# A change to a kernel

A Trainium2 kernel in raw Bass. Each change is traced through the code before it is run; then its result is given, and at the end why.

## The inputs

From the reference program:

~~~python
D_MODEL = 1024
BATCH = 1
SEQ = 1024
DEPTH = 1
DEC_BATCH = 8
DEC_SEQ = 4
PAST_LEN = 1024
PAGE_SIZE = 128
N_HEADS = 8
HEAD_DIM = 64
N_KV_HEADS = 2
GROUP = N_HEADS // N_KV_HEADS
NSA_WIDTH = N_HEADS * HEAD_DIM
KV_WIDTH = N_KV_HEADS * HEAD_DIM
CMP_LEN = 32
CMP_STRIDE = 16
CMP_HIDDEN = 128
SLC_BLK = 64
TOP_N = 16
WINDOW = 512
Q_BLOCK = 128
ROPE_THETA = 10000.0
ATTN_SCALE = HEAD_DIM ** -0.5
FORCE_BONUS = 1e4
NEG_INF = -1e30
GMLP_WIDTH = 512
GMLP_GROUPS = 8
GMLP_GROUP_DIM = GMLP_WIDTH // GMLP_GROUPS
GMLP_CHUNK = 128
N_MEM = 256
CROSS_HEADS = 4
CROSS_HEAD_DIM = D_MODEL // CROSS_HEADS
CROSS_SCALE = CROSS_HEAD_DIM ** -0.5
D_FF = -(-8 * D_MODEL // (3 * 256)) * 256
NORM_EPS = 1e-6
IN_SIZES = (NSA_WIDTH, KV_WIDTH, KV_WIDTH, KV_WIDTH, KV_WIDTH, KV_WIDTH, KV_WIDTH, N_HEADS * 3,
            GMLP_WIDTH, GMLP_WIDTH, D_MODEL, D_MODEL)
IN_WIDTH = sum(IN_SIZES)
IN_SPLITS = tuple(sum(IN_SIZES[:i + 1]) for i in range(len(IN_SIZES) - 1))
~~~

The reference program's inputs, by name, type and shape:

~~~text
x_prompt: float32 [1, 1024, 1024]
x_sample: float32 [8, 4, 1024]
mem_prompt: float32 [1, 256, 1024]
cache_cmp_k: float32 [1, 80, 128, 2, 64]
cache_cmp_v: float32 [1, 80, 128, 2, 64]
cache_slc_k: float32 [1, 80, 128, 2, 64]
cache_slc_v: float32 [1, 80, 128, 2, 64]
page_table: int32 [8, 8]
state_win_k: float32 [1, 8, 512, 2, 64]
state_win_v: float32 [1, 8, 512, 2, 64]
cache_mem_k: float32 [1, 8, 256, 4, 256]
cache_mem_v: float32 [1, 8, 256, 4, 256]
g_mix: float32 [1, 1024]
w_in: float32 [1, 1024, 4376]
cmp_pe: float32 [1, 2, 32, 64]
cmp_w1: float32 [1, 2, 32, 64, 128]
cmp_w2: float32 [1, 2, 128, 64]
gmlp_ln_g: float32 [1, 512]
gmlp_ln_b: float32 [1, 512]
gmlp_ws: float32 [1, 8, 128, 128]
gmlp_bs: float32 [1, 8, 128]
w_branch_a: float32 [1, 512, 1024]
w_branch_b: float32 [1, 512, 1024]
w_out: float32 [1, 1024, 1024]
g_cross: float32 [1, 1024]
g_mem: float32 [1, 1024]
w_cq: float32 [1, 1024, 1024]
w_ck: float32 [1, 1024, 1024]
w_cv: float32 [1, 1024, 1024]
w_co: float32 [1, 1024, 1024]
g_ffn: float32 [1, 1024]
w_gate: float32 [1, 1024, 2816]
w_up: float32 [1, 1024, 2816]
w_down: float32 [1, 2816, 1024]
g_final: float32 [1024]
~~~

## The kernel

This version passes the check below. Parts that the changes do not touch are left out, as marked.

~~~python
from contextlib import ExitStack, nullcontext
import numpy as np
import concourse.bass as bass
from concourse import mybir
ALU = mybir.AluOpType
ACT = mybir.ActivationFunctionType
F32 = mybir.dt.float32
F32R = mybir.dt.float32r
I32 = mybir.dt.int32
X = mybir.AxisListType.X
P = 128
D = 1024
KD = D // P
NP = 1024
NB = 8
NS = 4
TS = NB * NS
T = NP + TS
NT = NP // P
CH = 3
C = T // CH
HD = 64
G = 4
CMP = 63
SRC = NB + 1
PAIRS = 512
PAGES = 8
N_POOL = 80
WIN = 512
NM = 256
# ... lines 31 to 33 left out
NEG = -1e30
# ... lines 35 to 49 left out
    causal = np.concatenate([np.zeros((P, NP - P), np.float32), diag], axis=1)
# ... lines 51 to 85 left out
class Chain:
    def __init__(self, eng, sem):
        self.eng, self.sem, self.n = eng, sem, 0
    def __call__(self, ins):
        self.n += 1
        ins.then_inc(self.sem, 1)
        self.eng.wait_ge(self.sem, self.n)
class SplitStream:
    def __init__(self, sb, sem, ctx, name, depth, sets, rounds_on_act=False, loads=2, later=False, raw=None):
        self.sets, self.rounds_on_act, self.loads = sets, rounds_on_act, loads
        self.raw = sb(ctx, f"{name}_raw", [P, 2, depth, P]) if raw is None else raw
        self.w_hi, self.w_lo = [None, None], [None, None]
        if not later:
            self.place_halves(sb, ctx, name, depth)
        self.w_in = [sem(f"{name}_w{s}") for s in range(2)]
        self.rounded, self.split, self.passed, self.done, self.freed = (
            sem(f"{name}_{x}") for x in ("rounded", "split", "passed", "done", "freed"))
    def load_tile(self, sp, it, step, m, copies):
        sp.wait_ge(self.split, step * it + (m + 1))
        for dst, src in copies:
# ... lines 106 to 140 left out
        last = first + tiles - 2
# ... lines 142 to 175 left out
    def multiply(self, pe, first, tiles, groups, ready=None):
# ... lines 177 to 179 left out
    def place_halves(self, sb, ctx, name, depth, slots=(0, 1)):
# ... lines 181 to 188 left out
    def take_tile(self, eng, it, step, m, use, n=0):
# ... lines 190 to 204 left out
def products(ps, hi, lo, depth=KD):
    return lambda b, c: [(ps[b][:, 0:C], 0, [(hi[:, k, cols(c)], lo[:, k, cols(c)]) for k in range(depth)])]
def flat(x):
    return x.rearrange("p a t -> p (a t)")
# ... lines 209 to 213 left out
    at = b * PAGES + q * half
# ... lines 215 to 227 left out
BOTH = 2 * CMP
# ... lines 229 to 231 left out
    def __init__(self, sem):
        self.table_in, self.rows_in, self.scaled, self.turned, self.kept = (sem(f"mem_{x}") for x in ("table", "rows", "scaled", "turned", "kept"))
        self.squared, self.rooted, self.inverted = (sem(f"mem_{x}") for x in ("squared", "rooted", "inverted"))
        self.done, self.key_kept, self.full, self.row_kept, self.stored = (sem(f"mem_{x}") for x in ("done", "key_kept", "full", "row_kept", "stored"))
        self.key_w_in, self.w_in = [sem(f"mem_key_w{n}") for n in range(4)], [sem(f"mem_w{h}") for h in range(2)]
    def place(self, spare):
        self.normed, self.rows, self.keys = (flat(spare[:, n:n + 2, :])[:, 0:2 * D] for n in (0, 4, 6))
        self.normed, self.keys = (x.rearrange("p (k c) -> p k c", k=KD) for x in (self.normed, self.keys))
# ... lines 240 to 255 left out
    def __init__(self, sem, sb, ctx):
        self.ws, self.tril = sb(ctx, "ws", [P, 8, P]), sb(ctx, "tril", [P, P])
        self.lane, self.bias = sb(ctx, "lane", [TS, 8, TS]), sb(ctx, "bias", [P, 4, P])
        self.ln_g, self.ln_b = sb(ctx, "ln_g", [P, 512]), sb(ctx, "ln_b", [P, 512])
        self.loaded, self.ws_in = sem("gm_loaded"), sem("gm_ws_in")
# ... lines 261 to 270 left out
    def __init__(self, sem, sb, ctx, mem):
        self.mem = mem
        self.home = sb(ctx, "hid", [P, 2 * 2 * SRC * CMP])
        self.kv = self.home[:, 0:12 * P].rearrange("p (s n c) -> p s n c", s=2, n=6)
        self.gv = self.home[0:TS, 12 * P:12 * P + 512]
        self.kv_out, self.gv_out = [sem(f"kv_out{s}") for s in range(2)], sem("gv_out")
        self.count = [0, 0]
# ... lines 278 to 284 left out
    def __init__(self, nc, sem, ctx):
        self.causal, self.hidden = (ctx.enter_context(nc.sbuf_tensor(name, shape, F32, side="right"))
                                    for name, shape in (("causal", [P, NP]), ("hidden", [P, NT, CMP])))
        self.loaded = sem("mask_in")
# ... lines 289 to 295 left out
    def __init__(self, sem, name, src, hi, lo, gain=None):
        self.src, self.hi, self.lo, self.gain = src, hi, lo, gain
        self.rounded, self.split = sem(f"{name}_x_rounded"), sem(f"{name}_x_split")
# ... lines 299 to 314 left out
    def __init__(self, sem, name, xT, hi, lo, gain, ones, eps, scratch, sq):
        super().__init__(sem, name, [xT[:, k] for k in range(KD)], hi, lo, gain)
        self.xT, self.ones, self.eps = xT, ones, eps
        self.part, self.root = (scratch[:, C * CH * a:C * CH * (a + 1)].rearrange("p (k t) -> p k t", t=C) for a in range(2))
        self.sq = sq
        self.cleared, self.squares, self.spread, self.rooted, self.ready = (
            sem(f"{name}_{x}") for x in ("cleared", "squares", "spread", "rooted", "ready"))
# ... lines 322 to 348 left out
    at = slice(n * P, (n + 1) * P)
# ... lines 350 to 355 left out
def build(nc, i, o):
    with ExitStack() as top, nc.allow_non_contiguous_dma(reason="small tables"):
        taken = []
        def sem(name):
            taken.append(nc.alloc_semaphore(name))
            return taken[-1]
# ... lines 362 to 365 left out
        def sb(ctx, name, shape, dt=F32):
            return ctx.enter_context(nc.sbuf_tensor(name, shape, dt))
        def sb_right(ctx, name, shape, dt=F32):
            return ctx.enter_context(nc.sbuf_tensor(name, shape, dt, side="right"))
        def banks(ctx, n):
            return [ctx.enter_context(nc.psum_tensor(f"bank{k}_{nc.next_id()}", [P, 512], F32)) for k in range(n)]
        ident = sb(top, "ident", [P, P])
# ... lines 373 to 381 left out
        with ExitStack() as mid:
            qk = sb(mid, "qk", [P, 10, T])
            wide = mid.enter_context(ExitStack())
            tail = mid.enter_context(ExitStack())
            with ExitStack() as mix:
                uv = sb(mix, "uv", [P, 8, T])
                with ExitStack() as early:
                    mem = Memory(sem)
                    with ExitStack() as first:
                        gr = first.enter_context(nc.sbuf_tensor("gr", [P, T], F32, side="right"))
                        xT = first.enter_context(nc.sbuf_tensor("x_first", [P, KD, T], F32, side="right"))
                        with ExitStack() as parts:
                            hi, lo = halved(parts, "mix")
                            mem.place(xT)
                            project(nc, i, sem, sb, banks, xT, x_kept, hi, lo, qk, uv, gr, gate_kept, ident, ones, eps, gains, G_MIX, mem)
                        vtok = sb(mix, "vtok", [P, NT, 2, P])
                        gates = sb(mix, "gates", [P, NT + 1, 24])
                        ck = sb(mix, "ck", [P, SRC, CMP])
                        cv = sb(mix, "cv", [CMP, SRC, P])
                        table = sb(mix, "table", [1, NB * PAGES], I32)
                        both = sb(mix, "ck_both", [P, BOTH]), sb(mix, "cv_both", [P, P])
                        w1 = sb(early, "w1", [P, 2, 16, P])
                        pe_in = sb(early, "pe_in", [P, 2, 16])
                        mem.w = sb(early, "mem_w", [P, 2, KD, 512])
                        key_pages = [mem.w[:, b // 4].rearrange("p k c -> p (k c)").rearrange("p (b j c) -> p b j c", b=4, j=4)[:, b % 4] for b in range(NB)]
                        page_in = [[[sem(f"page_in{k}_{b}_{q}") for q in range(2)] for b in range(NB)] for k in range(2)]
                        rows_out = RowStores(sem, sb, early, mem)
                        with ExitStack() as parts:
                            tables = RowTables(sem, sb, parts)
                            rope(nc, i, sem, sb, banks, qk, ident, eps, gains[:, G_MEM], mem, tables, rows_out.home[:])
# ... lines 412 to 425 stand in the diff
                        attend_sample(nc, i, o, sem, sb, banks, qk, uv, vtok, gates, ck, cv, oT, ident, table, keys, key_in, st, both)
                    clear_semaphores()
# ... lines 428 to 430 left out
                    merge(nc, i, sem, sb, banks, st, oT, uv, qk, hi, lo, gate_kept, to_out)
            xT = sb(mid, "xT", [P, KD, T])
            with ExitStack() as held:
# ... lines 434 to 436 left out
                with ExitStack() as parts:
                    late = LateNorm(sem, "cq", xT, hi, lo, gains[:, G_CROSS], ones, eps, flat(qk[:, 8:10, :]), sb(parts, "cq_sq", [P, C])[:])
# ... lines 439 to 464 left out
        ps = banks(ctx, 6)
        tp = banks(ctx, 2)
# ... lines 467 to 480 left out
        x_stored, sigmoid_done, chain = sem("x_stored"), sem("sigmoid_done"), sem("mix_chain")
# ... lines 482 to 695 left out
        done, sin_done, cos_done = sem("roped"), sem("rope_sin"), sem("rope_cos")
# ... lines 697 to 765 left out
def rows_and_gmlp(nc, i, o, sem, sb, banks, gT, qk, uv, vtok, gates, ident, table, w1, pe_in, mem, mk_kept, tables, rows_out, key_pages, page_in):
    with ExitStack() as ctx:
        ws, tril, lane, bias, ln_g, ln_b, loaded, ws_in = (
            tables.ws, tables.tril, tables.lane, tables.bias, tables.ln_g, tables.ln_b, tables.loaded, tables.ws_in)
# ... lines 770 to 782 left out
        copied, v_kept, v_rooted, var_ready, chain, vn_ready, s_used = (
            sem(f"rw_{x}") for x in ("copied", "v_kept", "rooted", "var", "chain", "vn", "s_used"))
        gates_done, gv_copied = sem("gates_done"), sem("gv_copied")
        cmp_in = sem("cmp_in")
        after = []
# ... lines 788 to 794 left out
        with nc.Block() as block:
# ... lines 796 to 932 left out
            def _(dve):
# ... lines 934 to 960 left out
                def spatial(t):
# ... lines 962 to 964 left out
                    if t < NT:
                        dve.tensor_tensor(sp_t[:, s], y, bias[:], ALU.add).then_inc(s_used, 1)
                    else:
                        dve.tensor_tensor(sp_t[:, s, :, 0:TS].rearrange("p a (b i) -> p a b i", b=NB),
                                          y[:, :, 0:TS].rearrange("p a (b i) -> p a b i", b=NB),
                                          bias[:, :, 0:NS].unsqueeze(2).to_broadcast([P, 4, NB, NS]), ALU.add).then_inc(s_used, 1)
                    dve.wait_ge(s_used, t + 1)
                    dve.tensor_tensor(uv[:, 0:4, at(t)], sp_t[:, s, :, 0:r], uv[:, 0:4, at(t)], ALU.mult)
                dve.wait_ge(loaded, 16 * 5)
                dve.wait_ge(lane_full, 1)
                dve.tensor_tensor(wlane[:].rearrange("p g (b i) -> p g b i", b=NB),
                                  mem_ps[1][0:TS, 0:8 * NS].rearrange("p (g i) -> p g i", g=8).unsqueeze(2).to_broadcast([TS, 8, NB, NS]),
                                  lane[:].rearrange("p g (b i) -> p g b i", b=NB), ALU.mult).then_inc(lane_kept, 1)
                layer_norm(0)
                for t in range(NT + 1):
# ... lines 980 to 986 stand in the diff
        hid = rows_out.home[:].rearrange("p (k h n) -> p k h n", k=2, h=2)
        first_pairs = sb(ctx, "pairs", [P, 2, 5, 8, PAIRS // 8])
        pairs = [flat(uv[:, 4:8, :])[:, 0:2 * 4 * PAIRS].rearrange("p (h b j c) -> p h b j c", h=2, b=4, j=8), first_pairs[:]]
        value_pages = sb(ctx, "pages", [P, NB, 4, 2 * P])
        pages = [key_pages, [value_pages[:, b] for b in range(NB)]]
        ps = banks(ctx, 8)
        turned = [sem(f"pair_turned{a}") for a in range(2)]
# ... lines 994 to 1000 stand in the diff
            return range(b0, min(b1, NB))
        first_turn = [0]
# ... lines 1003 to 1009 left out
        with nc.Block() as block:
# ... lines 1011 to 1013 left out
            def _(sp):
# ... lines 1015 to 1017 left out
                rows_out.wait_memory(sp)
# ... lines 1019 to 1022 left out
            def _(pool):
                for b in range(4, NB):
                    gather(pool, mybir.EngineType.Pool, 0, b, 1)
                rows_out.wait_memory(pool)
                for b in range(NB):
                    gather(pool, mybir.EngineType.Pool, 1, b, 1)
                pool.memset(cv_both[:], 0.0)
                pool.memset(ck_both[:], 0.0).then_inc(cleared, 1)
# ... lines 1031 to 1037 stand in the diff
                    k = CMP_STEPS[s][0]
                    b, q = paged(s)[n], first_turn[s] + n
                    for half in range(2):
                        pe.wait_ge(page_in[k][b][half], 8 * PAGES)
# ... lines 1042 to 1047 left out
                def output(s):
# ... lines 1049 to 1057 left out
                    else:
                        for b in range(b0, b1):
                            for h in range(2):
                                at = P * ((b - b0) % 4) + HD * h
                                last = pe.matmul(ps[6 + (b - b0) // 4][0:CMP, at:at + HD], hid[:, 1, h, b * CMP:(b + 1) * CMP], w2[:, 1],
                                                 start=True, stop=True, skip_group_check=True)
                    last.then_inc(out_done, 1)
                for n in range(4):
                    turn(0, n)
                for s, (k, n) in enumerate(CMP_STEPS):
                    b0, b1 = CMP_HALF[n]
# ... lines 1069 to 1074 stand in the diff
                        if s == 2 and h == 0:
                            pe.wait_ge(out_kept, 1)
                        for j in range(16):
                            if n == 0 and h == 0:
                                bias = pe.matmul(ps[7 - k][:, 0:1], w1[:, k, j], pe_in[:, k, j:j + 1], start=j == 0, stop=j == 15)
                                if j == 15:
                                    bias.then_inc(bias_sum, 1)
# ... lines 1082 to 1094 left out
            def keep(eng, a, copy, s, which):
                k, n = CMP_STEPS[s]
                for m in which:
                    if s >= 2:
                        eng.wait_ge(summed, 2 * (s - 1))
                    if m < len(paged(s)):
                        q = first_turn[s] + m
                        eng.wait_ge(turned[a], q + 1)
                        src = [ps[2 * a + q % 2][HD * h:HD * h + HD, :].rearrange("p (c j) -> p j c", j=8) for h in range(2)]
                    else:
                        src = [qk[HD * h:HD * h + HD, 4 + k, 0:NP].rearrange("p (c j a) -> p a j c", j=8, a=2)[:, a] for h in range(2)]
# ... lines 1106 to 1111 left out
            def _(act):
                def gelu(s, h):
# ... lines 1114 to 1116 left out
                    act.activation(hid[:, k, h, b0 * CMP:b1 * CMP], ps[4 + h][:, 0:(b1 - b0) * CMP],
                                   ACT.Gelu_apprx_tanh, bias=pe_sum[:, k:k + 1]).then_inc(gelu_done, 1)
                keep(act, 0, act.copy, 0, range(4))
                rows_out.wait_rows(act)
                for s in range(4):
                    n = len(sources(s + 1)) if s < 3 else 0
# ... lines 1123 to 1128 stand in the diff
            @block.vector
            def _(dve):
                def keep_out(s):
# ... lines 1132 to 1134 left out
                    if k == 0:
                        dve.tensor_copy(ck[:, b0:b1, :].rearrange("p b n -> p (b n)"), ps[6 + n][:, 0:(b1 - b0) * CMP]).then_inc(out_kept, 1)
                        return
                    for m in range(b0, b1, 4):
                        e = min(m + 4, b1)
                        dve.tensor_copy(cv[:, m:e, :].rearrange("p b c -> p (b c)"), ps[6 + (m - b0) // 4][0:CMP, 0:(e - m) * P]).then_inc(out_kept, 1)
                keep(dve, 1, dve.tensor_copy, 0, range(4))
                for s in range(4):
                    n = len(sources(s + 1)) if s < 3 else 0
                    keep(dve, 1, dve.tensor_copy, s + 1, range(0, min(n, 3))) if n else None
                    if s in (0, 2):
# ... lines 1146 to 1156 stand in the diff
        window = sb(ctx, "window", [P, 5 * P])
        cs = sb(ctx, "cs", [P, 2, 8, CMP])
        kept_probs = sb(ctx, "probs", [P, RING - 1, 2, NP])
        probs = [kept_probs[:, 0], kept_probs[:, 1], kept_probs[:, 2], flat(qk[:, 4:6, :])[:, 0:2 * NP].rearrange("p (h c) -> p h c", h=2)]
        turned = flat(uv[:, 4:8, :])[:, 0:32 * P].rearrange("p (u h b c) -> p u h b c", u=2, h=2, b=8)
        c_turned = sb(ctx, "c_turned", [BOTH, 2, G, P])
        low = sb(ctx, "low", [P, 4, 2])
        total = sb(ctx, "total", [P, 4, 2])
        factor = sb(ctx, "factor", [P, 4, 2])
        cmx = sb(ctx, "cmx", [P, 2, 8])
        ctotal = sb(ctx, "ctotal", [P, 2, 8])
        s_banks = banks(ctx, 4)
        tp = banks(ctx, 2)
        out = banks(ctx, 2)
        ck_both, cv_both = both[0], both[1][0:BOTH]
        window_in, cv_in, win_out = sem("window_in"), sem("at_cv_both"), sem("win_out")
        score, lowered, expd, divided, normed, pt, pv, out_kept, chain = (
            sem(f"at_{x}") for x in ("score", "lowered", "exp", "divided", "normed", "pt", "pv", "out_kept", "chain"))
        kept = [sem(f"at_kept{k}") for k in range(2)]
        c_low, c_shift, c_exp, c_factor, c_normed = (sem(f"at_c_{x}") for x in ("low", "shift", "exp", "factor", "normed"))
        units = [(t, n // 2, ("sel", "win")[n % 2]) if n >= 0 else (t, None, "cmp") for t in range(NT) for n in range(-1, 8)]
# ... lines 1178 to 1183 stand in the diff
            n = blocks(u) * P
            return [(0, 8 * CMP)] if units[u][2] == "cmp" else [(c, min(512, n - c)) for c in range(0, n, 512)]
        def groups(u):
            nb = blocks(u)
            if units[u][2] == "cmp":
                return [(None, 0, G)]
            return [(h, b, min(b + 4, nb)) for h in range(2) for b in range(0, nb, 4)]
        first_piece, first_low, first_group = [0], [0], [0]
# ... lines 1192 to 1198 left out
        with nc.Block() as block:
# ... lines 1200 to 1211 left out
            def _(pool):
                def shift(t):
                    pool.wait_ge(c_low, t + 1)
                    pool.tensor_tensor(cs[:, t % 2], cs[:, t % 2], cmx[:, t % 2].unsqueeze(2).to_broadcast([P, 8, CMP]), ALU.subtract).then_inc(c_shift, 1)
                def norm_cmp(t):
                    pool.wait_ge(c_factor, t + 1)
                    pool.tensor_tensor(cs[:, t % 2], cs[:, t % 2], ctotal[:, t % 2].unsqueeze(2).to_broadcast([P, 8, CMP]), ALU.mult).then_inc(c_normed, 1)
                def norm(u):
                    t, g, kind = units[u]
                    n = blocks(u) * P
                    pool.wait_ge(divided, plain(u) + 1)
                    for h in range(2):
# ... lines 1224 to 1232 stand in the diff
                        else:
                            norm(u + 1)
                    if u + 3 < len(units) and units[u + 3][2] == "cmp":
                        shift(units[u + 3][0])
            @block.tensor
            def _(pe):
                def scores(u):
# ... lines 1240 to 1242 left out
                    for n, (c, w) in enumerate(pieces(u)):
                        piece = first_piece[u] + n
                        if piece >= 2:
                            pe.wait_ge(lowered, lows_to(piece - 2))
# ... lines 1247 to 1250 left out
                        else:
                            tile = 6 if kind == "sel" else 8
                            for h in range(2):
                                at = slice(HD * h, HD * h + HD)
                                last = pe.matmul(s[h][:, 0:w], qk[at, g, qt], qk[at, tile, k0 + c:k0 + c + w], start=True, stop=True,
                                                 tile_position=(HD * h, 0))
                        last.then_inc(score, 1)
                def turn(u, half):
                    t, _, kind = units[u]
                    for n, (h, b0, b1) in enumerate(groups(u)):
                        if n // 2 != half:
                            continue
                        q = first_group[u] + n
                        if kind == "cmp":
                            pe.wait_ge(c_normed, t + 1)
                        else:
                            pe.wait_ge(normed, 2 * plain(u) + h + 1)
                        if q >= 2:
                            pe.wait_ge(kept[q % 2], q // 2)
# ... lines 1270 to 1279 stand in the diff
                    if kind == "cmp":
                        return
                    o_ps = out[g % 2]
                    for q in range(first_group[u + 1] - 2, first_group[u + 1]):
                        pe.wait_ge(kept[q % 2], q // 2 + 1)
                    if kind == "sel":
                        if u == 1:
                            pe.wait_ge(cv_in, 32)
                        if t or g >= 2:
                            pe.wait_ge(out_kept, G * t + g - 1)
                        pe.matmul(o_ps[:, 0:P], cv_both[:], c_turned[:, t % 2, g], start=True, stop=False, skip_group_check=True)
                    k0 = 0 if kind == "sel" else max(t - 4, 0)
                    for b in range(blocks(u)):
                        for h in range(2):
                            last = pe.matmul(o_ps[HD * h:HD * h + HD, 0:P], vtok[:, k0 + b, int(kind == "win"), HD * h:HD * h + HD],
# ... lines 1295 to 1305 stand in the diff
                        values(u - 1)
                values(len(units) - 1)
            def keep(eng, copy, which, u, half):
                for n, (h, b0, b1) in enumerate(groups(u)):
                    q = first_group[u] + n
                    if q % 2 != which or n // 2 != half:
                        continue
                    eng.wait_ge(pt, q + 1)
# ... lines 1314 to 1326 left out
            def _(act):
                def exp(u):
                    t, _, kind = units[u]
                    if kind == "cmp":
                        act.wait_ge(c_shift, t + 1)
                        flat_cs = cs[:, t % 2].rearrange("p h n -> p (h n)")
                        act.activation(flat_cs, flat_cs, ACT.Exp).then_inc(c_exp, 1)
                        return
                    n = blocks(u) * P
                    for h in range(2):
                        act.wait_ge(lowered, first_low[u + 1] - 1 + h)
                        pr = probs[u % RING][:, h, 0:n]
                        act.activation(pr, pr, ACT.Exp, bias=low[:, u % 4, h:h + 1], scale=-1.0,
                                       accum_out=total[:, u % 4, h:h + 1]).then_inc(expd, 1)
                def keep_out(u):
# ... lines 1342 to 1352 stand in the diff
                        keep_out(u - 1)
                keep_out(len(units) - 1)
            @block.vector
            def _(dve):
                ch = Chain(dve, chain)
                def lower(u, half):
                    t, _, kind = units[u]
                    if half >= len(pieces(u)):
                        return
# ... lines 1362 to 1368 stand in the diff
                        dve.wait_ge(lowered, first_low[u + 1])
                        ch(dve.tensor_reduce(cmx[:, t % 2], cs[:, t % 2], X, ALU.max))
                        dve.tensor_scalar(cmx[:, t % 2], cmx[:, t % 2], NEG / 10, None, ALU.max).then_inc(c_low, 1)
                        return
                    n = blocks(u) * P
# ... lines 1374 to 1381 stand in the diff
                        if half > 0:
                            dve.wait_ge(lowered, first_low[u] + 2 * half - 1 + h)
                        dve.tensor_tensor_reduce(probs[u % RING][:, h, c:c + w], s_banks[2 * ((first_piece[u] + half) % 2) + h][:, 0:w],
                                                 mask[:, c:c + w], -1.0, 3e38 if half == 0 else low[:, u % 4, h:h + 1],
                                                 ALU.add, ALU.min, low[:, u % 4, h:h + 1]).then_inc(lowered, 1)
                def divide(u):
                    t, _, kind = units[u]
                    if kind == "cmp":
                        s = t % 2
                        dve.wait_ge(c_exp, t + 1)
                        ch(dve.tensor_reduce(ctotal[:, s], cs[:, s], X, ALU.add))
                        ch(dve.tensor_scalar(ctotal[:, s], ctotal[:, s], 1e-30, None, ALU.max))
                        ch(dve.reciprocal(ctotal[:, s], ctotal[:, s]))
                        gate = gates[:, t, :].rearrange("p (h g j) -> p g h j", h=2, g=4)[:, :, :, 0]
                        by_group = ctotal[:, s].rearrange("p (g h) -> p g h", g=4)
                        dve.tensor_tensor(by_group, by_group, gate, ALU.mult).then_inc(c_factor, 1)
# ... lines 1398 to 1414 stand in the diff
    W_AT, S_AT = 0, 1020
    CMPC, ROWG, SC0, SC1 = 0, 128, 176, 208
    with ExitStack() as ctx:
        spare = flat(uv[:, 4:8, :])
        own_value = sb(ctx, "own_value", [P, 12, P])
        values = [x.rearrange("p (j c) -> p j c", j=12) for x in (
            spare[:, 0:12 * P], spare[:, 12 * P:24 * P], vtok[:].rearrange("p t s c -> p (t s c)")[:, 0:12 * P])]
        values += [own_value[:]] + [keys[:, b] for b in range(4)]
        probs = [qk[:, 4:6, :].rearrange("p a t -> p (a t)"), sb(ctx, "probs_s", [P, SEL0 + NP])[:]]
# ... lines 1424 to 1427 left out
        small, same = both
# ... lines 1429 to 1442 left out
        tp = banks(ctx, 2)
        out, misc = banks(ctx, 2)
        LOWC, SUMC, INVC, LEAST, PICK = range(5)
        LOW = {"win": 5, "sel": 6}
        SUM = {"win": 7, "sel": 8}
        INV = {"win": 9, "sel": 10}
        loaded, zeroed, q_ready, masks_set, drop_set, drop_ready = (
            sem(f"sa_{x}") for x in ("loaded", "zeroed", "q", "masks", "drop_set", "drop"))
        c_score, c_low, c_exp, c_norm, by_block, summed = (sem(f"sa_c_{x}") for x in ("score", "low", "exp", "norm", "block", "sum"))
        block_kept, score, lowered, expd, normed, pv, row_kept, chain = (
            sem(f"sa_{x}") for x in ("block_kept", "score", "lowered", "exp", "normed", "pv", "row_kept", "chain"))
# ... lines 1454 to 1456 left out
        units = [("key", n) for n in range(9)] + [("cmp", 0)] + [("key", n) for n in range(9, 24)]
# ... lines 1458 to 1529 left out
                def scores(grp):
                    for n in range(12 * grp + 10, 12 * grp + 12):
                        after("key", n)
                    if grp:
                        pe.wait_ge(lowered, 3)
                    for m in range(5):
                        for bb in range(4):
                            b = 4 * grp + bb
                            k = keys[:, b].rearrange("p j c -> p (j c)")
                            new_k = slice(NP + NS * b, NP + NS * b + NS)
                            at, rhs = ((S_AT + NS, k[:, 0:512]), (S_AT + NS + 512, k[:, 512:1024]), (W_AT, k[:, 1024:1536]),
                                       (W_AT + WIN, qk[:, 8, new_k]), (S_AT, qk[:, 6, new_k]))[m]
                            last = pe.matmul(wide[32 * bb:32 * bb + 32, at:at + rhs.shape[-1]], q_rows[:, b, :], rhs, start=True, stop=True,
                                             skip_group_check=True, tile_position=(0, 32 * bb))
                    last.then_inc(score, 1)
# ... lines 1545 to 1631 left out
                def exp(grp, kind):
                    at, n = span(kind)
                    act.wait_ge(lowered, 3 * grp + (1 if kind == "win" else 3))
                    p = probs[grp][:, at:at + n]
                    act.activation(p, p, ACT.Exp, bias=one[:, LOW[kind], grp:grp + 1], scale=-1.0,
                                   accum_out=one[:, SUM[kind], grp:grp + 1]).then_inc(expd, 1)
# ... lines 1638 to 1691 left out
                def lower(grp, part):
                    if part == 0:
                        dve.wait_ge(score, grp + 1)
                        dve.wait_ge(masks_set, 5)
                    elif part == 1:
                        dve.wait_ge(drop_set, grp + 1)
                    else:
                        dve.wait_ge(lowered, 3 * grp + 2)
                    kind = "win" if part == 0 else "sel"
                    at, src, n, mask = ((WIN0, W_AT, WIN + NS, mask_w[:]), (SEL0 - NS, S_AT, NS + 512, mask_s[grp][:, 0:NS + 512]),
                                        (SEL0 + 512, S_AT + NS + 512, 512, mask_s[grp][:, NS + 512:NS + NP]))[part]
                    low = one[:, LOW[kind], grp:grp + 1]
                    dve.tensor_tensor_reduce(probs[grp][:, at:at + n], wide[:, src:src + n], mask, -1.0, low if part == 2 else 3e38,
                                             ALU.add, ALU.min, low).then_inc(lowered, 1)
# ... lines 1706 to 1732 left out
        ps = banks(ctx, 6)
        parts = Parts(sem, "ab", [oT[:, k] for k in range(4)] + [uv[:, k] for k in range(4)], hi, lo)
        sg_used, chain = sem("ab_sg_used"), sem("ab_chain")
# ... lines 1736 to 1795 left out
def add_product(nc, name, sem, banks, w, st, m0, parts, done_chunks, xT, late, next_copies, x_kept=None):
# ... lines 1797 to 1799 left out
        ps = banks(ctx, 6)
# ... lines 1801 to 1864 left out
        ps = banks(ctx, 6)
# ... lines 1866 to 1912 left out
        ps = [psum[:, b // 2, 512 * (b % 2):512 * (b % 2) + 512] for b in range(6)]
        sums = [psum[:, 3, 512 * b:512 * b + 512] for b in range(2)]
        gain_in, turned, squared, rooted, divided, done = (sem(f"y_{x}") for x in ("gain", "turned", "squared", "rooted", "divided", "done"))
# ... lines 1916 to 1922 left out
        silu, chain = sem("ff_silu"), sem("ff_chain")
        plan, at = [], m0
# ... lines 1925 to 2088 left out
    units = [(t, h) for t in range(NT) for h in range(4)]
    N, AHEAD = len(units), 3
    with ExitStack() as ctx:
        probs = sb(ctx, "cprobs", [P, 4, NM])
        turned = sb(ctx, "cturned", [P, 2, NM])
        top_, total, one_over = (sb(ctx, f"cp_{x}", [P, 4]) for x in ("top", "total", "one_over"))
        s_banks = banks(ctx, 4)
        tp = banks(ctx, 2)
        out = banks(ctx, 2)
        score, peak, expd, divided, normed, pt, pt_kept, pv, out_kept = (
            sem(f"cp_{x}") for x in ("score", "peak", "exp", "divided", "normed", "pt", "pt_kept", "pv", "out"))
# ... lines 2100 to 2106 left out
                def scores(u):
                    t, h = units[u]
                    if u >= 4:
                        pe.wait_ge(expd, u - 3)
                    for k in range(2):
                        last = pe.matmul(s_banks[u % 4][:, 0:NM], qk[:, 2 * h + k, t * P:(t + 1) * P], mkT[:, 2 * h + k, :], start=k == 0, stop=k == 1)
                    last.then_inc(score, 1)
# ... lines 2114 to 2147 left out
                def exp(u):
                    act.wait_ge(peak, u + 1)
                    if u >= 4:
                        act.wait_ge(pt, u - 3)
                    act.activation(probs[:, u % 4], s_banks[u % 4][:, 0:NM], ACT.Exp, bias=top_[:, u % 4:u % 4 + 1],
                                   accum_out=total[:, u % 4:u % 4 + 1]).then_inc(expd, 1)
# ... lines 2154 to 2169 left out
                def divide(u):
                    dve.wait_ge(expd, u + 1)
                    if u >= 4:
                        dve.wait_ge(normed, u - 3)
                    dve.reciprocal(one_over[:, u % 4:u % 4 + 1], total[:, u % 4:u % 4 + 1]).then_inc(divided, 1)
# ... lines 2175 to 2196 left out
        probs = sb(ctx, "cs_probs", [P, 2, NM])
        turned = sb(ctx, "cs_turned", [P, 2, 2, P])
        one = sb(ctx, "cs_one", [P, 2, 4])
        tp = banks(ctx, 4)
        sc = banks(ctx, 2)
        out = banks(ctx, 2)
        zeroed, q_ready, turns, score, peak, expd, normed, pv, chain = (
            sem(f"cs_{x}") for x in ("zeroed", "q", "turns", "score", "peak", "exp", "normed", "pv", "chain"))
        kept = [sem(f"cs_kept{k}") for k in range(2)]
        row_kept = [sem(f"cs_row_kept{k}") for k in range(2)]
        units = [("key", n) for n in range(24)] + [("prob", 0)] + [("key", n) for n in range(24, 32)]
# ... lines 2208 to 2260 left out
                def scores(grp):
                    pe.wait_ge(q_ready, KD)
                    for n in (16 * grp + 14, 16 * grp + 15):
                        after("key", n)
                    for k in range(KD):
                        for bb in range(4):
                            last = pe.matmul(sc[grp][32 * bb:32 * bb + 32, 0:NM], q_rows[:, k, 4 * grp + bb, :], kT[bb][:, k, :], start=k == 0, stop=k == KD - 1,
                                             tile_position=(0, 32 * bb), skip_group_check=True)
                    last.then_inc(score, 1)
# ... lines 2270 to 2327 left out
                def exp(grp):
                    act.wait_ge(peak, grp + 1)
                    act.activation(probs[:, grp], sc[grp][:, 0:NM], ACT.Exp, bias=one[:, grp, 0:1],
                                   accum_out=one[:, grp, 1:2]).then_inc(expd, 1)
# ... lines 2332 to 2388 left out
~~~

## The check

Each version is built for the chip and then run in the instruction-level simulator with its race detector on. The run must end, and the outputs must be finite and agree with the reference within bounds. A version can fail by a data race, a semaphore race, a deadlock, NaN or inf, wrong values, a read of memory that it has not written, or a refusal by the build. The simulator fills memory that was never written with NaN and refuses most reads of bytes that still belong to an earlier tile.

## Change 1, to the kernel above

~~~diff
--- before.py
+++ after.py
@@ -412,14 +412,15 @@
                             rows_and_gmlp(nc, i, o, sem, sb, banks, gr[0:24], qk, uv, vtok, gates, ident, table, w1, pe_in, mem, mk_kept, tables, rows_out, key_pages, page_in)
                     masked = mix.enter_context(ExitStack())
                     masks = Masks(nc, sem, masked)
-                    compress(nc, i, sem, sb, banks, qk, uv, ck, cv, ident, table, w1, pe_in, masks, key_pages, page_in, rows_out, both)
+                    first = FirstTile(sem, qk, uv)
+                    compress(nc, i, sem, sb, banks, qk, uv, ck, cv, ident, table, w1, pe_in, masks, key_pages, page_in, rows_out, both, gates, first)
                     clear_semaphores()
                 with ExitStack() as att:
                     oT = sb(att, "oT", [P, G, T])
                     with ExitStack() as sampled:
                         keys = sb(sampled, "keys", [P, NB, 12, P])
                         key_in = [sem(f"sa_key{b}") for b in range(NB)]
-                        attend_prompt(nc, i, o, sem, sb, banks, qk, uv, vtok, gates, both, cv, oT, ident, table, keys, key_in, masks)
+                        attend_prompt(nc, i, o, sem, sb, banks, qk, uv, vtok, gates, both, cv, oT, ident, table, keys, key_in, masks, first)
                         masked.close()
                         st = SplitStream(sb_right, nc.alloc_semaphore, wide, "mid", KD, 3, rounds_on_act=True, loads=3, later=True)
                         st.place_halves(sb_right, wide, "mid", KD, (0,))
@@ -980,7 +981,94 @@
                     if t < NT:
                         layer_norm(t + 1)
                     spatial(t)
-def compress(nc, i, sem, sb, banks, qk, uv, ck, cv, ident, table, w1, pe_in, masks, key_pages, page_in, rows_out, both):
+class FirstTile:
+    UNITS = 2 * G
+    def __init__(self, sem, qk, uv):
+        self.qk = qk
+        self.cs = qk[:, 4, 0:8 * CMP].rearrange("p (h n) -> p h n", h=8)
+        self.probs = [qk[:, (7, 9)[n // 4], 2 * P * (n % 4):2 * P * (n % 4 + 1)].rearrange("p (h c) -> p h c", h=2) for n in range(self.UNITS)]
+        small = flat(uv[:, 4:8, :])[:, 2 * 4 * PAIRS:2 * 4 * PAIRS + 64]
+        self.low, self.total, self.factor = (small[:, 16 * a:16 * a + 16].rearrange("p (n h) -> p n h", h=2) for a in range(3))
+        self.cmx, self.ctotal = small[:, 48:56], small[:, 56:64]
+        self.c_score, self.c_added, self.c_low, self.c_shift, self.c_exp, self.c_factor = (
+            sem(f"first_c_{x}") for x in ("score", "added", "low", "shift", "exp", "factor"))
+        self.score, self.lowered, self.exped, self.divided, self.ck_ready = (sem(f"first_{x}") for x in ("score", "lowered", "exp", "divided", "ck"))
+    def scores(self, pe, ps, ck_both):
+        pe.wait_ge(self.ck_ready, 2)
+        for g in range(G):
+            last = pe.matmul(ps[0][:, g * BOTH:(g + 1) * BOTH], self.qk[:, g, 0:P], ck_both, start=True, stop=True)
+        last.then_inc(self.c_score, 1)
+        for n in range(self.UNITS):
+            if n == 2:
+                pe.wait_ge(self.c_added, 1)
+            if n in (4, 6):
+                pe.wait_ge(self.lowered, 2 * (n - 2))
+            for h in range(2):
+                at = slice(HD * h, HD * h + HD)
+                last = pe.matmul(self.bank(ps, n, h), self.qk[at, n // 2, 0:P], self.qk[at, (6, 8)[n % 2], 0:P], start=True, stop=True,
+                                 tile_position=(HD * h, 0), skip_group_check=True)
+            last.then_inc(self.score, 1)
+    def bank(self, ps, n, h):
+        return ps[((1, 2), (3, 0))[n // 2 % 2][h]][:, P * (n % 2):P * (n % 2) + P]
+    def shift(self, pool):
+        pool.wait_ge(self.c_low, 1)
+        pool.tensor_tensor(self.cs, self.cs, self.cmx.unsqueeze(2).to_broadcast([P, 8, CMP]), ALU.subtract).then_inc(self.c_shift, 1)
+    def norms(self, pool, gates):
+        pool.wait_ge(self.c_factor, 1)
+        pool.tensor_tensor(self.cs, self.cs, self.ctotal.unsqueeze(2).to_broadcast([P, 8, CMP]), ALU.mult)
+        for n in range(self.UNITS):
+            pool.wait_ge(self.divided, n + 1)
+            for h in range(2):
+                j = 3 * (4 * h + n // 2) + 1 + n % 2
+                pool.tensor_scalar(self.probs[n][:, h], self.probs[n][:, h], self.factor[:, n, h:h + 1], gates[:, 0, j:j + 1], ALU.mult, ALU.mult)
+    def exp(self, act, n):
+        for h in range(2):
+            act.wait_ge(self.lowered, 2 * n + h + 1)
+            act.activation(self.probs[n][:, h], self.probs[n][:, h], ACT.Exp, bias=self.low[:, n, h:h + 1], scale=-1.0,
+                           accum_out=self.total[:, n, h:h + 1]).then_inc(self.exped, 1)
+    def exps(self, act):
+        self.exp(act, 0)
+        act.wait_ge(self.c_shift, 1)
+        cs = self.cs.rearrange("p h n -> p (h n)")
+        act.activation(cs, cs, ACT.Exp).then_inc(self.c_exp, 1)
+        for n in range(1, self.UNITS):
+            self.exp(act, n)
+    def lower_compressed(self, dve, ch, ps, hidden):
+        dve.wait_ge(self.c_score, 1)
+        dve.tensor_tensor(self.cs, ps[0][:, 0:8 * CMP].rearrange("p (h n) -> p h n", h=8),
+                          hidden[:, 0].unsqueeze(1).to_broadcast([P, 8, CMP]), ALU.add).then_inc(self.c_added, 1)
+        dve.wait_ge(self.c_added, 1)
+        ch(dve.tensor_reduce(self.cmx, self.cs, X, ALU.max))
+        dve.tensor_scalar(self.cmx, self.cmx, NEG / 10, None, ALU.max).then_inc(self.c_low, 1)
+    def divide_compressed(self, dve, ch, gates):
+        dve.wait_ge(self.c_exp, 1)
+        ch(dve.tensor_reduce(self.ctotal, self.cs, X, ALU.add))
+        ch(dve.tensor_scalar(self.ctotal, self.ctotal, 1e-30, None, ALU.max))
+        ch(dve.reciprocal(self.ctotal, self.ctotal))
+        by_group = self.ctotal.rearrange("p (g h) -> p g h", g=4)
+        dve.tensor_tensor(by_group, by_group, gates[:, 0, :].rearrange("p (h g j) -> p g h j", h=2, g=4)[:, :, :, 0], ALU.mult).then_inc(self.c_factor, 1)
+    def lower(self, dve, ps, causal, n):
+        dve.wait_ge(self.score, n - n % 2 + 2)
+        for h in range(2):
+            dve.tensor_tensor_reduce(self.probs[n][:, h], self.bank(ps, n, h), causal[:, NP - P:NP], -1.0, 3e38,
+                                     ALU.add, ALU.min, self.low[:, n, h:h + 1]).then_inc(self.lowered, 1)
+    def divide(self, dve, n):
+        dve.wait_ge(self.exped, 2 * n + 2)
+        dve.reciprocal(self.factor[:, n], self.total[:, n]).then_inc(self.divided, 1)
+    def lowers(self, dve, ch, ps, masks, gates):
+        dve.wait_ge(masks.loaded, 32)
+        self.lower_compressed(dve, ch, ps, masks.hidden)
+        for n in range(2):
+            self.lower(dve, ps, masks.causal, n)
+        self.divide_compressed(dve, ch, gates)
+        for n in range(2, 4):
+            self.lower(dve, ps, masks.causal, n)
+        for n in range(self.UNITS):
+            if n in (0, 2):
+                for m in range(n + 4, n + 6):
+                    self.lower(dve, ps, masks.causal, m)
+            self.divide(dve, n)
+def compress(nc, i, sem, sb, banks, qk, uv, ck, cv, ident, table, w1, pe_in, masks, key_pages, page_in, rows_out, both, gates, first):
     with ExitStack() as ctx:
         w2 = sb(ctx, "w2", [P, 2, HD])
         pe_sum = sb(ctx, "pe_sum", [P, 2])
@@ -994,7 +1082,7 @@
         kept = [sem(f"pair_kept{a}") for a in range(2)]
         summed, gelu_done, out_done, out_kept = (sem(f"cmp_{x}") for x in ("summed", "gelu", "out", "out_kept"))
         ck_both, cv_both = both[0], both[1][0:BOTH]
-        cleared = sem("cmp_cleared")
+        cleared, chain = sem("cmp_cleared"), sem("cmp_chain")
         w2_in, bias_sum, bias_kept = (sem(f"cmp_{x}") for x in ("w2", "bias_sum", "bias"))
         def paged(s):
             b0, b1 = CMP_HALF[CMP_STEPS[s][1]]
@@ -1031,7 +1119,9 @@
                 pool.wait_ge(cleared, 1)
                 pool.wait_ge(out_kept, 2)
                 for h in range(2):
-                    pool.tensor_copy(ck_both[HD * h:HD * h + HD, CMP * h:CMP * h + CMP], ck[HD * h:HD * h + HD, NB, :])
+                    pool.tensor_copy(ck_both[HD * h:HD * h + HD, CMP * h:CMP * h + CMP], ck[HD * h:HD * h + HD, NB, :]).then_inc(first.ck_ready, 1)
+                first.shift(pool)
+                first.norms(pool, gates)
             @block.tensor
             def _(pe):
                 def turn(s, n):
@@ -1069,6 +1159,8 @@
                     todo = list(range(len(paged(s + 1)))) if s < 3 else []
                     for a in range(2):
                         pe.wait_ge(kept[a], kept_to(s))
+                    if s == 3:
+                        first.scores(pe, ps, ck_both[:])
                     for h in range(2):
                         if s > 0:
                             pe.wait_ge(gelu_done, 2 * (s - 1) + h + 1)
@@ -1123,6 +1215,8 @@
                     keep(act, 0, act.copy, s + 1, range(0, min(n, 3))) if n else None
                     if s in (0, 2):
                         act.wait_ge(bias_kept, s // 2 + 1)
+                    if s == 3:
+                        first.exps(act)
                     gelu(s, 0)
                     keep(act, 0, act.copy, s + 1, range(3, n)) if n else None
                     gelu(s, 1)
@@ -1146,11 +1240,13 @@
                         k = s // 2
                         dve.wait_ge(bias_sum, k + 1)
                         dve.tensor_copy(pe_sum[:, k:k + 1], ps[7 - k][:, 0:1]).then_inc(bias_kept, 1)
+                    if s == 3:
+                        first.lowers(dve, Chain(dve, chain), ps, masks, gates)
                     if s > 0:
                         keep_out(s - 1)
                     keep(dve, 1, dve.tensor_copy, s + 1, range(3, n)) if n else None
                 keep_out(3)
-def attend_prompt(nc, i, o, sem, sb, banks, qk, uv, vtok, gates, both, cv, oT, ident, table, keys, key_in, masks):
+def attend_prompt(nc, i, o, sem, sb, banks, qk, uv, vtok, gates, both, cv, oT, ident, table, keys, key_in, masks, first):
     RING = 4
     with ExitStack() as ctx:
         causal, hidden = masks.causal, masks.hidden
@@ -1178,6 +1274,10 @@
         def blocks(u):
             t, _, kind = units[u]
             return G if kind == "cmp" else t + 1 if kind == "sel" else min(t + 1, 5)
+        done = 9
+        EARLY_EXP = {3: done, 6: done + 1}
+        def probs_of(u, h):
+            return first.probs[u - 1][:, h] if u < done else probs[u % RING][:, h]
         def plain(u):
             return u - u // 9 - 1
         def pieces(u):
@@ -1224,9 +1324,11 @@
                         j = 3 * (4 * h + g) + (1 if kind == "sel" else 2)
                         pr = probs[u % RING][:, h, 0:n]
                         pool.tensor_scalar(pr, pr, factor[:, u % 4, h:h + 1], gates[:, t, j:j + 1], ALU.mult, ALU.mult).then_inc(normed, 1)
-                shift(0)
-                norm_cmp(0)
-                for u in range(len(units)):
+                pool.sem_inc(c_shift, 1)
+                pool.sem_inc(c_normed, 1)
+                pool.sem_inc(normed, 2 * plain(done + 1))
+                shift(1)
+                for u in range(done - 1, len(units)):
                     if u + 1 < len(units):
                         if units[u + 1][2] == "cmp":
                             norm_cmp(units[u + 1][0])
@@ -1270,10 +1372,10 @@
                         for b in range(b0, b1):
                             at = slice((b - b0) * P, (b - b0 + 1) * P)
                             if kind == "cmp":
-                                src = cs[:, t % 2, 2 * b:2 * b + 2].rearrange("p h n -> p (h n)")
+                                src = (cs[:, t % 2] if t else first.cs)[:, 2 * b:2 * b + 2].rearrange("p h n -> p (h n)")
                                 last = pe.transpose(tp[q % 2][0:BOTH, at], src, ident[:])
                             else:
-                                last = pe.transpose(tp[q % 2][:, at], probs[u % RING][:, h, b * P:(b + 1) * P], ident[:])
+                                last = pe.transpose(tp[q % 2][:, at], probs_of(u, h)[:, b * P:(b + 1) * P], ident[:])
                         last.then_inc(pt, 1)
                 def values(u):
                     t, g, kind = units[u]
@@ -1295,11 +1397,12 @@
                                              turned[:, u % 2, h, b], start=False, stop=kind == "win" and b == blocks(u) - 1,
                                              tile_position=(0, HD * h), skip_group_check=True)
                     last.then_inc(pv, 1)
-                for u in range(3):
+                pe.sem_inc(score, first_piece[done])
+                for u in range(done, done + 3):
                     scores(u)
                 for u in range(len(units)):
                     turn(u, 0)
-                    if u + 3 < len(units):
+                    if done <= u < len(units) - 3:
                         scores(u + 3)
                     turn(u, 1)
                     if u > 0:
@@ -1342,11 +1445,13 @@
                     t, g, _ = units[u]
                     act.wait_ge(pv, plain(u) + 1)
                     act.copy(oT[:, g, t * P:(t + 1) * P], out[g % 2][:, 0:P]).then_inc(out_kept, 1)
-                exp(0)
-                exp(1)
+                act.sem_inc(c_exp, 1)
+                act.sem_inc(expd, 2 * plain(done + 1))
                 for u in range(len(units)):
                     keep(act, act.copy, 1, u, 0)
-                    if u + 2 < len(units):
+                    if u in EARLY_EXP:
+                        exp(EARLY_EXP[u])
+                    if done <= u < len(units) - 2:
                         exp(u + 2)
                     keep(act, act.copy, 1, u, 1)
                     if u > 0 and units[u - 1][2] == "win":
@@ -1362,7 +1467,7 @@
                     if kind == "cmp":
                         dve.wait_ge(score, first_piece[u] + 1)
                         s = s_banks[2 * (first_piece[u] % 2)]
-                        if t >= 2:
+                        if t >= 3:
                             dve.wait_ge(pt, first_group[u - 18] + 1)
                         dve.tensor_tensor(cs[:, t % 2], s[:, 0:8 * CMP].rearrange("p (h n) -> p h n", h=8),
                                           hidden[:, t].unsqueeze(1).to_broadcast([P, 8, CMP]), ALU.add).then_inc(lowered, 1)
@@ -1374,8 +1479,8 @@
                     mask = window if kind == "win" and t >= 4 else causal[:, NP - n:NP]
                     if kind == "win" and t == 4:
                         dve.wait_ge(window_in, 16)
-                    if u >= RING:
-                        dve.wait_ge(pt, first_group[u - RING + 1])
+                    if u >= done + RING or u == done + 2:
+                        dve.wait_ge(pt, first_group[u - RING + 1] if u >= done + RING else 1)
                     c, w = pieces(u)[half]
                     dve.wait_ge(score, first_piece[u] + half + 1)
                     for h in range(2):
@@ -1398,17 +1503,22 @@
                         return
                     dve.wait_ge(expd, 2 * plain(u) + 2)
                     dve.reciprocal(factor[:, u % 4], total[:, u % 4]).then_inc(divided, 1)
-                for u in range(3):
+                dve.sem_inc(lowered, first_low[done])
+                dve.sem_inc(c_low, 1)
+                dve.sem_inc(c_factor, 1)
+                dve.sem_inc(divided, plain(done + 1))
+                for u in range(done, done + 3):
                     lower(u, 0)
-                divide(0)
                 for u in range(len(units)):
                     keep(dve, dve.tensor_copy, 0, u, 0)
-                    if u + 1 < len(units):
+                    if u == 6:
+                        divide(done)
+                    if done <= u < len(units) - 1:
                         divide(u + 1)
-                    if u + 3 < len(units):
+                    if done <= u < len(units) - 3:
                         lower(u + 3, 0)
                     keep(dve, dve.tensor_copy, 0, u, 1)
-                    if u + 3 < len(units):
+                    if done <= u < len(units) - 3:
                         lower(u + 3, 1)
 def attend_sample(nc, i, o, sem, sb, banks, qk, uv, vtok, gates, ck, cv, oT, ident, table, keys, key_in, st, both):
     WIN0, CMP0, SEL0, X0, XN = 0, 516, 583, 512, 71
~~~

### Trace

1. Hunks in order.
   - Build: creates `FirstTile` and passes it to `compress` and `attend_prompt`.
   - `FirstTile`: 11 semaphores. Views are `qk[:, 4, 0:504]`, the first 1024 columns of qk 7 and 9, and 64 columns of uv after 4096.
   - `compress`: new `cmp_chain`; pool, PE, ACT and DVE work at `s == 3`, PE and DVE in banks 0-3.
   - `attend_prompt`: units 0 to 8 lose their score/exp/norm work. Semaphores are prefilled by `sem_inc`, the opening loops of `scores` and `lower` start at `done = 9`, and waits in `lower` change.

2. Shapes. `flat(uv[:, 4:8, :])` has 4*1056 = 4224 columns. `small` takes 4096..4160, in bounds. `pairs[0]` takes 0:4096 and attend's `turned` 0:4096, so neither meets `small`. Low, total and factor take 48 columns, cmx and ctotal 16. Probs take 8 units of 256 columns over two rows: `2 * P * (n % 4 + 1)` ends at 1024, so the sample columns 1024..1055 of qk stay intact.

3. Who else reads qk 4, 7 and 9? The compression source is `qk[..., 4 + k, 0:NP]`. Row 4 belongs to k = 0, steps 0 and 1, and is read by `keep` on ACT and DVE. The first write of `cs` is on DVE after `c_score`, and PE reaches that only after both `pe.wait_ge(kept[a], kept_to(s))` at s = 3. Those reads are therefore over. Rows 7 and 9 hold values; `vtok` carries them by then, and `compress` takes no `vtok`. No printed line of the two phases reads prompt columns of 7 or 9; the omitted SP lines cannot be checked.

4. Banks 0-3 at s = 3. They hold pair transposes for `keep`, and the same `kept` waits cover both engines. `todo` is empty for s = 3, so no transpose returns.
   - The compressed scores fill bank 0, 4*126 = 504 columns.
   - n = 0,1 use banks 1,2. n = 2,3 use 3,0 after `c_added >= 1`, when DVE has read bank 0.
   - n = 4,5 reuse 1,2 after `lowered >= 4`; n = 6,7 reuse 3,0 after `lowered >= 8`.
   - DVE waits `score >= n - n % 2 + 2`, so both units sharing a bank are written before either is read.

   Is there a collision between row tiles? h = 0 always lands in banks 1 or 3 and h = 1 in 2 or 0, so two row tiles never share a bank. The Trainium skill's PSUM page warns of exactly that pair; this layout avoids it.

5. Can the s = 3 section deadlock? PE waits `ck_ready >= 2`. Pool's two copies each increment it, after `out_kept >= 2`, which DVE's `keep_out(0)` and `keep_out(1)` give in iterations 1 and 2, before `first.lowers`. Output(1) is on an omitted line, but `keep_out(1)` precedes DVE's `keep(..., range(3, n))` for step 3, whose `kept` PE already awaited. Now the cycle:
   - PE issues c_score, n = 0, n = 1, then waits c_added.
   - DVE adds, reduces, gives c_low, then lowers 0 and 1.
   - Pool shifts. ACT does exp 0 (`lowered >= 2`), then c_shift, then the compressed exp.
   - DVE `divide_compressed` gets c_exp, then lowers 2 and 3 at `score >= 4`, which PE issued after c_added.
   - DVE loop n = 0 lowers 4,5 (PE needed lowered 4); n = 2 lowers 6,7 (PE needed 8, reached after unit 3).
   - `divide(n)` waits `exped >= 2n + 2`, and ACT runs in the same order. Last trip: 16.

   ACT runs `exps` before gelu(3, 0). PE at s = 3 needs only gelu_done 5 and 6, from step 2. DVE's `keep_out(2)` follows the lowers; nothing in the early section awaits it. The section drains.

6. Ordering of small operands. cmx and ctotal steps go through `ch`; `c_added` is waited before the reduce. cs passes DVE, pool (c_low), ACT (c_shift), DVE (c_exp), pool (c_factor), each with a wait. Low is read after lowered, total after exped, factor after divided. Pool touches only SBUF. The mask slice is awaited by `dve.wait_ge(masks.loaded, 32)`; the two masks fit 32, though the loads are omitted. The norms carry no increment, so PE reading them next phase rests on the end of the block. The old ck_both copies, also without increment, crossed the same boundary, followed by `clear_semaphores()`; those lines are not printed.

7. Values. Unit u = n + 1 is group n // 2, sel then win. Tiles `(6, 8)[n % 2]`, gate column `3*(4h+g)+1+n%2`, and the diagonal mask `causal[:, NP - P:NP]` match the old expressions at t = 0. Score layout (g, h) matches `by_group`.

8. Prefill counts. first_piece[9] = 9; first_low[9] = 1 + 16 = 17; plain(10) = 10 - 1 - 1 = 8. So divided gets 8, normed and expd 16, and each compressed semaphore 1. Each `sem_inc` stands on the engine that later increments that semaphore, before those instructions. Does a second source meet a wait? normed 17 needs norm(10); score 10 needs scores(9); neither can be met early.

9. Attend loops, first trips. PE: scores(9), (10) with pieces 9, 10 covered by lowered 17; piece 11 waits for lower(9). DVE: lower(9), lower(10), then lower(11), which waits `pt >= 1`. Probs slot 3 is qk 4:6 and covers `first.cs`; the one group of unit 0 reads it, and pt 1 follows all four transposes. PE's turn(0, 0) comes after scores(11), which waits nothing from lower(11). No cycle.
   - Pool: shift(1) on c_low 2; u = 8 does norm_cmp(1) on c_factor 2; u = 9 does norm(10) on divided 9.
   - ACT: exp(9) at u = 3, exp(10) at u = 6, exp(11) at u = 9.
   - DVE: divide(9) at u = 6, divide(10) at u = 9, lower(12) at u = 9.
   - PE turn(9) needs c_normed 2, which follows divide(9), before any stop on turn(9).

10. Reuse. Units 10, 11, 12 take slots 2, 3, 0, unused as the early ones live in `first`. u = 13 has first_group[10], and from there the old rule holds. cs slot 0 at t = 2 is fresh; slot 1 at t = 3 waits unit u - 18. Middle trip u = 30: scores(33), exp(32), divide(31), lower(33), as before. Last trips stop at `len - 3`, `len - 2` and `len - 1`, matching the old guards.

11. Semaphore space: 12 more on a total that cannot be formed. The visible groups look below the 256 on the core, of which some are reserved. No SBUF tensor is added.

12. Weighing: no printed line gives a fault. The riskiest access is lower(11) overwriting `first.cs`, closed by the `u == done + 2` wait on pt 1. Remaining doubt lies in omitted users of qk 7 and 9 and the mask load count. The forecast is a pass.

Verdict before the run: it passes the check (chance of passing: 82 in 100).

### Result

The version passed the check. It also gave the right result on a Trainium2 chip.

## Why change 1 passed

A near version failed with a data race:

~~~text
PsumBankConflict: PSUM bank conflict (core 0): DVE READ(bank1_2802) and the earlier PE WRITE(bank1_2802) both use PSUM bank 1, partitions 0-31, and nothing orders them: the earlier instruction is PE instruction #3181 and engine DVE is only synchronized with PE instructions through #3176.
Prior Instruction I-4572 :  PE Matmult out=[dt.float32@bank1_2802_set+384:[[512, 128], [1, 128]]] in=[dt.float32@qk_set+8448:[[10560, 64], [1, 128]], dt.float32@qk_set+1056:[[10560, 64], [1, 128]]] start_tensor_calc=True stop_tensor_calc=True tile_size=(64, 128) tile_position=(0, 0) 
[cut]
~~~

From that version to this one (the hunks that bear on the fault; 3 others are left out):

~~~diff
--- before.py
+++ after.py
@@ -1000,6 +1000,8 @@
         last.then_inc(self.c_score, 1)
         for n in range(self.UNITS):
-            if n == 4:
+            if n == 2:
                 pe.wait_ge(self.c_added, 1)
+            if n in (4, 6):
+                pe.wait_ge(self.lowered, 2 * (n - 2))
             for h in range(2):
                 at = slice(HD * h, HD * h + HD)
@@ -1008,5 +1010,5 @@
             last.then_inc(self.score, 1)
     def bank(self, ps, n, h):
-        return ps[(1, 2)[h] if n < 4 else (3, 0)[h]][:, P * (n % 4):P * (n % 4) + P]
+        return ps[((1, 2), (3, 0))[n // 2 % 2][h]][:, P * (n % 2):P * (n % 2) + P]
     def shift(self, pool):
         pool.wait_ge(self.c_low, 1)
@@ -1047,5 +1049,5 @@
         dve.tensor_tensor(by_group, by_group, gates[:, 0, :].rearrange("p (h g j) -> p g h j", h=2, g=4)[:, :, :, 0], ALU.mult).then_inc(self.c_factor, 1)
     def lower(self, dve, ps, causal, n):
-        dve.wait_ge(self.score, n + 1)
+        dve.wait_ge(self.score, n - n % 2 + 2)
         for h in range(2):
             dve.tensor_tensor_reduce(self.probs[n][:, h], self.bank(ps, n, h), causal[:, NP - P:NP], -1.0, 3e38,
@@ -1063,7 +1065,8 @@
             self.lower(dve, ps, masks.causal, n)
         for n in range(self.UNITS):
+            if n in (0, 2):
+                for m in range(n + 4, n + 6):
+                    self.lower(dve, ps, masks.causal, m)
             self.divide(dve, n)
-            if n + 4 < self.UNITS:
-                self.lower(dve, ps, masks.causal, n + 4)
 def compress(nc, i, sem, sb, banks, qk, uv, ck, cv, ident, table, w1, pe_in, masks, key_pages, page_in, rows_out, both, gates, first):
     with ExitStack() as ctx:
~~~

The easiest place to break is PSUM banks 1 and 2: the tensor engine writes later score units while the Vector engine lowers earlier ones.

The near version put units 0 to 3 into the same bank per head, `(1, 2)[h] if n < 4`, at different columns, and `lower` waited only `n + 1`. The message's write is `bank1` at +384 with qk row 8 (8448 = 8 * 1056) as the moving operand: unit 3, h = 0. Counting back, #3176 is unit 0's second matmul, so the reader is likely `lower` of unit 0, released by `score` 1 with unit 3's write unordered. Disjoint columns did not help.

The deciding rule, in the Trainium skill's PSUM page and in the message, goes by bank and partition quadrant, not by address.

Here a bank holds only a pair. `dve.wait_ge(self.score, n - n % 2 + 2)` holds the read until both of the pair are written. The next pair goes to the other banks. `pe.wait_ge(self.c_added, 1)` frees bank 0, and `pe.wait_ge(self.lowered, 2 * (n - 2))` frees each pair for reuse, at 4 and 8. Lowering units 4,5 and then 6,7 together in `lowers` fits this order.

The trace in hindsight. The forecast was right. Step 4 decided it: pairs in banks 1,2 and 3,0, both units written before either is read, and reuse at `lowered` 4 and 8; all recount correctly. Step 8's 9, 17, 8 and 16 agree with the printed `pieces`, `plain` and increments; the lines that fill `first_piece` and `first_low` are left out.

One false phrase: step 10's "slots 2, 3, 0, unused". Slot 3 is `qk[:, 4:6, :]` and holds `first.cs`, as step 9 says; the `u == done + 2` wait on `pt` 1 protects it. Step 6's "those lines are not printed" is too wide: the `ck_both` copies and the call of `clear_semaphores()` stand in the diff, and only that function's body is left out.

Left-out lines carried step 3's "Rows 7 and 9 hold values", step 5's place of output(1), step 6's mask load and the end-of-block ordering. The pass settles these for the simulator, and the separate chip run gave the right result.

To carry over. When score tiles that one engine writes ahead and another reads share a PSUM bank, check that the reader waits for every write queued into that bank, and that reuse waits for every read, even where the columns are disjoint.
